# A change to a kernel

A Trainium2 kernel in raw Bass. Each change is traced through the code before it is run; then its result is given, and at the end why.

## The inputs

From the reference program:

~~~python
D_MODEL = 1024
BATCH = 1
SEQ = 512
DEPTH = 2
N_EVEN = (DEPTH + 1) // 2
N_ODD = DEPTH // 2
RMS_EPS = 1e-6
ROPE_THETA = 10000.0
Q_BLOCK = 128
GRID_W = 64
D_FF = 2816
A_HEADS = 4
A_DH = 64
A_QK = A_HEADS * 2 * A_DH
A_V = A_HEADS * 2 * A_DH
B_HEADS = 8
B_DH = 64
B_W = B_HEADS * B_DH
NA_ROWS = 8
NA_COLS = 16
C_WIDTH = 512
C_BLOCKS = 8
C_BW = C_WIDTH // C_BLOCKS
CONV_W = 4
RG_C = 8.0
D_HEADS = 8
D_NOPE = 64
D_ROPE = 32
D_VDIM = 64
D_Q_RANK = 256
D_KV_RANK = 128
EVEN_IN = 2 * A_QK + A_V + 3 * B_W
EVEN_MIX = A_V + B_W
ODD_IN = 2 * C_WIDTH + D_Q_RANK + D_KV_RANK + D_ROPE
ODD_MIX = C_WIDTH + D_HEADS * D_VDIM
kernel_name = "hybrid_diff_na_rglru_mla_encoder"
~~~

The reference program's inputs, by name, type and shape:

~~~text
x: float32 [1, 512, 1024]
ffn1_norm: float32 [2, 1024]
ffn1_wg: float32 [2, 1024, 2816]
ffn1_wu: float32 [2, 1024, 2816]
ffn1_wd: float32 [2, 2816, 1024]
mix_norm: float32 [2, 1024]
ffn2_norm: float32 [2, 1024]
ffn2_wg: float32 [2, 1024, 2816]
ffn2_wu: float32 [2, 1024, 2816]
ffn2_wd: float32 [2, 2816, 1024]
final_norm: float32 [1024]
ev_w_in: float32 [1, 1024, 3072]
ev_w_out: float32 [1, 1024, 1024]
diff_lam: float32 [1, 4, 64]
diff_subln: float32 [1, 128]
na_rpb: float32 [1, 8, 15, 31]
od_w_in: float32 [1, 1024, 1440]
od_w_out: float32 [1, 1024, 1024]
conv_w: float32 [1, 4, 512]
conv_b: float32 [1, 512]
rg_wa: float32 [1, 2, 8, 64, 64]
rg_ba: float32 [1, 2, 512]
rg_wx: float32 [1, 2, 8, 64, 64]
rg_bx: float32 [1, 2, 512]
rg_lam: float32 [1, 2, 512]
mla_gq: float32 [1, 256]
mla_gkv: float32 [1, 128]
mla_wuq: float32 [1, 256, 768]
mla_wukv: float32 [1, 128, 1024]
~~~

## The kernel

This version passes the check below. Parts that the changes do not touch are left out, as marked.

~~~python
from contextlib import ExitStack
import numpy as np
import concourse.bass as bass
from concourse import mybir
ACT = mybir.ActivationFunctionType
ALU = mybir.AluOpType
AX = mybir.AxisListType.X
F32 = mybir.dt.float32
F32R = mybir.dt.float32r
P = 128
SEQ, D, FF = 512, 1024, 2816
KD = D // P
TT = SEQ // P
NF = FF // P
PAIRS = NF // 2
UNIT = 2048
EPS = 1e-6
GRID_R, GRID_C = 8, 64
WIN = 32
WSTART = (0, 8, 24, 32)
# ... lines 21 to 26 left out
U_EVEN = FFN_UNITS
U_ODD = U_FFN[2] + FFN_UNITS
N_UNITS = 4 * FFN_UNITS + EVEN_UNITS + ODD_UNITS
NS = 3
RP = PAIRS - NS
HALF = SEQ // 2
# ... lines 33 to 35 left out
STEPS = ((0, A11, B11), (0, A12, B21), (0, S2, S2), (0, S3, S3), (0, S1, S1), (0, S4, B22), (1, A11, B11),
         (0, A22, S4), (1, S2, S2), (1, A12, B21), (1, S1, S1), (1, S3, S3), (1, S4, B22), (1, A22, S4))
N_STEP = len(STEPS)
def build_trunk(nc, xT, units, gains, consts, colvec, lamvec, rpb, ident_d, perm_d, rope_a, rope_d, masks_d, out):
    ctx = ExitStack()
    with ctx:
        def sem(name):
            return ctx.enter_context(nc.semaphore(name))
        def sb(name, shape, dt=F32, stack=ctx):
            return stack.enter_context(nc.sbuf_tensor(name, shape, dt))
        x = sb("x", [P, KD, SEQ])
        xg_mem = ExitStack()
        xgh = sb("xgh", [P, KD, SEQ], F32R, xg_mem)
        xgl = sb("xgl", [P, KD, SEQ], F32R, xg_mem)
# ... lines 50 to 54 left out
        rB = sb("rB", [P, SEQ])
# ... lines 56 to 59 left out
        ident = sb("ident", [P, P])
# ... lines 61 to 78 left out
        even_mem = ExitStack()
        oA = sb("oA", [P, 4, SEQ], F32, even_mem)
# ... lines 81 to 93 left out
        aTh = sb("aTh", [P, 2, TT, 2 * P], F32R, aT_mem)
        aTl = sb("aTl", [P, 2, TT, 2 * P], F32R, aT_mem)
        aT_mem.close()
# ... lines 97 to 102 left out
        diff_mem.close()
        qbh = sb("qbh", [P, 4, SEQ], F32R, even_mem)
        qbl = sb("qbl", [P, 4, SEQ], F32R, even_mem)
        kbh = sb("kbh", [P, 4, SEQ], F32R, even_mem)
        kbl = sb("kbl", [P, 4, SEQ], F32R, even_mem)
        vbh = sb("vbh", [P, TT, 512], F32R, even_mem)
        vbl = sb("vbl", [P, TT, 512], F32R, even_mem)
        pN = sb("pN", [P, 2, 5 * P], F32, even_mem)
        qb_mem = ExitStack()
        qb32 = sb("qb32", [P, 2, SEQ], F32, qb_mem)
        qb_mem.close()
        bTh = sb("bTh", [P, 2, 3, 2 * P], F32R, even_mem)
        bTl = sb("bTl", [P, 2, 3, 2 * P], F32R, even_mem)
        bm = sb("bm", [P, 2, 8, 8, WIN], F32, even_mem)
        sB = sqt[:, :, :].rearrange("p s (h k) -> p s h k", h=2)
        even_mem.close()
        odd_mem = ExitStack()
        ra = sb("ra", [P, 8, SEQ], F32, odd_mem)
        gc = sb("gc", [P, 4, SEQ], F32, odd_mem)
        rg_mem = ExitStack()
        u_mem = ExitStack()
        uh = sb("uh", [P, 4, SEQ], F32R, u_mem)
        ul = sb("ul", [P, 4, SEQ], F32R, u_mem)
        u_mem.close()
# ... lines 127 to 130 left out
        rg_mem.close()
# ... lines 132 to 163 left out
        ps = ctx.enter_context(nc.psum_tensor("ps", [P, 8, 512], F32))
        C_EPS, C_NLAM, C_KR = 0, 1, 2
        C_RN = 4
        C_NMX, C_SUM, C_REC, C_CF = 12, 16, 20, 24
# ... lines 168 to 170 left out
        recs = small[:, 80:88]
        V_CW, V_CB, V_BA, V_BX, V_LAM, V_GQ, V_GKV, V_SUB = 0, 16, 20, 28, 36, 44, 46, 47
        def col(c, n=1):
            return small[:, c:c + n]
# ... lines 175 to 185 left out
        w_half = sem("w_half")
# ... lines 187 to 213 left out
        def split_hi(act, c, p=0, n=UNIT):
            act.wait_ge(raw_in[c % 2], 16 * p + 16 * (c // 2 + 1))
            if c >= 2:
                act.wait_ge(w_half, 4 * p + 2 * (c - 1))
            nc.scalar.activation(wh[:, c % 2, 0:n], raw[:, c % 2, 0:n], ACT.Copy).then_inc(w_hi, 1)
        def split_lo(dve, c, p=0, n=UNIT):
            dve.wait_ge(w_hi, 2 * p + c + 1)
            nc.vector.tensor_tensor(wl[:, c % 2, 0:n], raw[:, c % 2, 0:n], wh[:, c % 2, 0:n].bitcast(F32),
                                    ALU.subtract).then_inc(w_lo, 1)
        def quarter(q):
            return slice(q * UNIT // 4, (q + 1) * UNIT // 4)
        def split_hi_part(act, c, q, nth):
# ... lines 226 to 228 left out
            ins = nc.scalar.activation(wh[:, c % 2, quarter(q)], raw[:, c % 2, quarter(q)], ACT.Copy)
            ins.then_inc(w_hi if q == 3 else w_hi_part, 1)
        def split_lo_part(pool, c, q, nth):
# ... lines 232 to 236 left out
            ins = nc.gpsimd.tensor_tensor(wl[:, c % 2, quarter(q)], raw[:, c % 2, quarter(q)],
# ... lines 238 to 242 left out
        def three(dst, lh, ll, rh, rl, first, last, onto=False):
            nc.tensor.matmul(dst, lh, rh, start=first, stop=False, skip_group_check=onto)
            nc.tensor.matmul(dst, lh, rl, start=False, stop=False, skip_group_check=onto)
            return nc.tensor.matmul(dst, ll, rh, start=False, stop=last, skip_group_check=onto)
        def block_T(pe, dst, c, m, width=P, step=256, nt=KD, m_step=P):
            s = c % 2
            for k in range(nt):
                o = k * step + m * m_step
                mm = three(dst, wh[:, s, o:o + width], wl[:, s, o:o + width],
                           xgh[:, k, :], xgl[:, k, :], k == 0, k == nt - 1)
            return mm
# ... lines 254 to 266 left out
        def finish_dve(dve, n, scale, last_unit, held=KD, split=None):
# ... lines 268 to 697 left out
        arms_done = sem("arms_done")
        rsa_done = sem("rsa_done")
        oan_done = sem("oan_done")
        mix_hi = sem("mix_hi")
        mix_lo = sem("mix_lo")
        mask_in = sem("mask_in")
        qb32_done = sem("qb32_done")
        qb_hi = sem("qb_hi")
        qb_lo = sem("qb_lo")
        vt_done = sem("vt_done")
        vb_hi = sem("vb_hi")
        vb_lo = sem("vb_lo")
# ... lines 710 to 760 left out
        STEP_SEMS = ("scores", "max", "exp", "rec", "turned", "hi", "lo", "pv")
        SN = {n: sem("n_" + n) for n in STEP_SEMS + ("scores_read", "o_hi", "o_lo")}
        SM = {n: sem("m_" + n) for n in STEP_SEMS + ("o",)}
        n_norm = sem("n_norm")
        n_norm2 = sem("n_norm2")
# ... lines 766 to 806 left out
        BE = U_EVEN
# ... lines 808 to 821 left out
        def diff_scores_pe(pe, i):
# ... lines 823 to 825 left out
            for m in range(2):
                r = slice(64 * m, 64 * m + 64)
                three(ps[:, b + m, :], qah[r, a, t * P:(t + 1) * P], qal[r, a, t * P:(t + 1) * P],
                      kah[r, a, :], kal[r, a, :], True, True).then_inc(sa_done, 1)
        def diff_max_dve(dve, i):
            b = 2 * (i % 2)
            dve.wait_ge(sa_done, 2 * i + 2)
            nc.vector.tensor_reduce(col(C_NMX + b, 2), ps[:, b:b + 2, :], AX, ALU.max,
                                    negate=True).then_inc(mxa_done, 1)
        def diff_exp_act(act, i):
            act.wait_ge(mxa_done, i + 1)
            if i >= 2:
                act.wait_ge(ta_done, i - 1)
            for m in range(2):
# ... lines 840 to 853 stand in the diff
                    diff_scores_pe(pe, i)
                j = i - 2
                if 0 <= j < 16:
# ... lines 857 to 861 left out
                    for k in range(TT):
                        mm = nc.tensor.transpose(ps[:, 4 + j % 2, k * P:(k + 1) * P],
                                                 eA[:, j % 2, 0, k * P:(k + 1) * P], ident[:, :])
# ... lines 865 to 878 left out
        def diff_act(act):
            for i in range(21):
                j = i - 2
                if 0 <= j < 16:
# ... lines 883 to 885 left out
                    nc.scalar.activation(aT_of(aTh, j), bank_of(j), ACT.Copy).then_inc(ah_done, 1)
                u = (i - 4) // 2
                if i % 2 and 0 <= u < 8:
                    act.wait_ge(pa_done, u + 1)
                    nc.scalar.activation(oA[:, u // 2, 2 * P * (u % 2):2 * P * (u % 2 + 1)],
                                         ps[:, 6 + u % 2, 0:2 * P], ACT.Copy).then_inc(oa_done, 1)
# ... lines 892 to 912 left out
        def diff_dve(dve):
            for i in range(20):
# ... lines 915 to 920 left out
                if 0 <= j < 16:
                    dve.wait_ge(ah_done, j + 1)
                    nc.vector.tensor_tensor(aT_of(aTl, j), bank_of(j), aT_of(aTh, j).bitcast(F32),
                                            ALU.subtract).then_inc(al_done, 1)
# ... lines 925 to 932 left out
        def diff_norm_act(act, a0):
            for a in (a0, a0 + 1):
                act.wait_ge(oa_done, 2 * a + 2)
                if a >= 2:
                    act.wait_ge(oan_done, a - 1)
                nc.scalar.activation(sqt[:, a % 2, :], oA[:, a, :], ACT.Square).then_inc(ssa_done, 1)
        def diff_sqrt_act(act, a0):
            for a in (a0, a0 + 1):
                act.wait_ge(asum_done, a + 1)
                nc.scalar.activation(sqt[:, a % 2, :], ps[:, 4 + a, :], ACT.Sqrt, bias=col(C_EPS),
                                     scale=1.0 / P).then_inc(arms_done, 1)
        def diff_norm_dve(dve, a):
            dve.wait_ge(arms_done, a + 1)
            nc.vector.reciprocal(sqt[:, a % 2, :], sqt[:, a % 2, :]).then_inc(rsa_done, 1)
            dve.wait_ge(rsa_done, a + 1)
            nc.vector.scalar_tensor_tensor(oA[:, a, :], oA[:, a, :], vec(V_SUB), sqt[:, a % 2, :],
                                           ALU.mult, ALU.mult).then_inc(oan_done, 1)
        def na_step(i):
            tp, h = i // 8, i % 8
            return tp, h, h // 2, slice(64 * (h % 2), 64 * (h % 2) + 64)
        def na_tile(i, t):
            tp = i // 8
            inner = t != tp
            return inner, (slice(0, 3) if inner else slice(0, 2) if tp == 0 else slice(1, 3))
        def na_probs(i, t):
# ... lines 958 to 964 stand in the diff
                pe.wait_ge(SN["scores_read"], i - 1)
            for t in range(2):
                w, q0 = WSTART[2 * tp + t], (2 * tp + t) * P
                keys = [k[rows, hp, :].rearrange("p (r c) -> p r c", r=GRID_R)[:, :, w:w + WIN]
# ... lines 969 to 1010 stand in the diff
            b, k = z // 4, z % 4
            c = BE + 12 + b // 4
            s = c % 2
            if k == 0:
# ... lines 1015 to 1020 stand in the diff
            mm = three(ps[:, 7, :], wh[:, s, o:o + P], wl[:, s, o:o + P], xgh[:, k, :], xgl[:, k, :], k == 0, k == 3)
            if k == 3:
                mm.then_inc(*((w_half, 2) if b % 4 == 3 else (wo_done, 1)))
        def wo_first_dve(dve, b):
            if b % 4 == 3:
                dve.wait_ge(w_half, 2 * (BE + 12 + b // 4 + 1))
            else:
                dve.wait_ge(wo_done, b - b // 4 + 1)
            nc.vector.tensor_tensor(x[:, b, :], ps[:, 7, :], x[:, b, :], ALU.add).then_inc(wo_read, 1)
        def wo_second_pe(pe):
            for b in range(KD):
                c = BE + 14 + b // 4
                s = c % 2
                pe.wait_ge(w_lo, c + 1)
                if b == 0:
                    pe.wait_ge(SN["lo"], 32)
                if b == 7:
                    pe.wait_ge(wo_read, 8)
                for k in range(4):
                    if b == 0:
                        pe.wait_ge(SN["o_lo"], (10, 12, 14, 16)[k])
                    o = k * 512 + (b % 4) * P
                    mm = three(ps[:, b, :], wh[:, s, o:o + P], wl[:, s, o:o + P],
                               xgh[:, 4 + k, :], xgl[:, 4 + k, :], k == 0, k == 3)
                    if b == 4 and k == 0:
# ... lines 1046 to 1052 stand in the diff
                act.wait_ge(pn_zero, 1)
            for t in range(2):
# ... lines 1055 to 1091 stand in the diff
            b = 2 * (i % 2)
            dve.wait_ge(bm_done, 2 if tp == 0 else 3 + h)
            dve.wait_ge(SN["scores"], 2 * i + 2)
# ... lines 1095 to 1148 stand in the diff
            n = heads.stop - heads.start
            rel = relb[:, heads, ::-1, w0:(w0 - WIN if w0 >= WIN else None):-1]
            mk = mask[:, kind:kind + 1, :].broadcast_to([P, 8 * n, WIN])
            nc.gpsimd.tensor_tensor(bm[:, slot, heads, :, :], rel, mk.rearrange("p (h j) c -> p h j c", h=n),
                                    ALU.add).then_inc(bm_done, 1)
        def na_pool(pool):
            pool.wait_ge(mask_in, 65 * 16)
            pool.wait_ge(al_done, 16)
            pool.wait_ge(oa_done, 8)
            nc.gpsimd.memset(pN[:, :, 0:3 * P], 0.0).then_inc(pn_zero, 1)
# ... lines 1159 to 1169 stand in the diff
                    pool.wait_ge(SN["scores_read"], j + 1)
                    bm_pool(pool, 0, 2, slice(j, j + 1))
        def mla_step(i):
            h, q0 = i // 2, 2 * P * (i % 2)
            return h, h // 2, slice(64 * (h % 2), 64 * (h % 2) + 64), q0
        def mla_bank(i):
            return 4 if i % 2 else 6
        def mla_scores_pe(pe, i, half):
            h, hp, rows, q0 = mla_step(i)
            b, v = h // 4, h % 4 // 2
            turned = slice(64, P) if h % 2 == 0 else slice(0, 64)
            nope = [(qb[rows, hp, q0:q0 + 2 * P], kb[rows, hp, :])
                    for qb, kb in ((qnh, knh), (qnh, knl), (qnl, knh))]
            rope = [(qb[turned, b, q0:q0 + 2 * P], kb[turned, v, :])
                    for qb, kb in ((qrh, krh), (qrh, krl), (qrl, krh))]
            if half == 0:
                pe.wait_ge(qn_lo, hp + 1)
                pe.wait_ge(kn_lo, hp + 1)
                pe.wait_ge(r_lo, 3 + b)
                if i >= 2:
                    pe.wait_ge(SM["exp"], 2 * (i - 1))
# ... lines 1191 to 1196 left out
            for s in range(3):
                for t in range(2):
# ... lines 1199 to 1203 left out
                    if i == 0 and half == 0 and s == 0 and t == 0:
                        mm.then_inc(w_half, 2)
        def mla_pe(pe):
            for i in range(19):
# ... lines 1208 to 1227 left out
                if 0 <= j < 16:
                    _, hp, _, _ = mla_step(j)
# ... lines 1230 to 1247 left out
        def mla_act(act):
            for i in range(20):
                j = i - 4
                if j >= 0:
                    _, hp, rows, q0 = mla_step(j)
# ... lines 1253 to 1277 left out
        def mla_max_dve(dve, i):
            b = 2 * (i % 2)
            dve.wait_ge(SM["scores"], 2 * i + 2)
            nc.vector.tensor_reduce(col(C_NMX + b, 2), ps[:, mla_bank(i):mla_bank(i) + 2, :], AX, ALU.max,
                                    negate=True).then_inc(SM["max"], 1)
        def mla_dve(dve):
            for i in range(18):
                j = i - 1
                if 0 <= j < 16:
                    rec = recs[:, 2 * (j % 2):2 * (j % 2) + 2]
# ... lines 1288 to 1304 left out
        def mla_pool(pool):
            for j in range(16):
                pool.wait_ge(SM["rec"], j + 1)
                for t in range(2):
                    rec = recs[:, 2 * (j % 2) + t:2 * (j % 2) + t + 1]
# ... lines 1310 to 1336 left out
        def even_load(act):
            act.wait_ge(x_new, 8)
            for dst, src in ((cosA, rope_a[0:P, :]), (sinA, rope_a[P:2 * P, :]), (permA, perm_d[:, 0:P])):
                act.dma_start(dst[:, :], src).then_inc(even_in, 16)
# ... lines 1341 to 1348 left out
        def even_pe(pe):
            pe.wait_ge(w_lo, BE + 1)
# ... lines 1351 to 1353 left out
            for i in range(2, 8):
# ... lines 1355 to 1358 left out
                block_T(pe, ps[:, qa_bank(i), :], c, i % 2).then_inc(w_half, 1)
# ... lines 1360 to 1363 left out
            for v in range(2):
                c = BE + 4 + v
                pe.wait_ge(w_lo, c + 1)
                for t in range(TT):
# ... lines 1368 to 1374 left out
                    if t % 2:
                        mm.then_inc(w_half, 1)
                    if v == 0 and t == 0:
                        rot_pe(pe, 7)
                if v == 0:
                    pe.wait_ge(qa_lo, 8)
# ... lines 1381 to 1409 stand in the diff
            even_load(act)
            for i in range(8):
                c = BE + i // 2
                if i % 2 == 0:
                    split_hi(act, c + 1)
# ... lines 1415 to 1417 left out
                if i == 1:
                    act.wait_ge(lam_done, 2)
                    nc.scalar.activation(col(C_LAM, 2), col(C_LAM, 2), ACT.Exp).then_inc(lam_exp, 1)
                if i >= 1:
                    qa_hi_act(act, i - 1)
            split_hi(act, BE + 5)
            qa_hi_act(act, 7)
            for v in range(2):
                c = BE + 4 + v
                if v:
                    split_hi(act, c + 1)
                for t in range(TT):
                    act.wait_ge(w_half, 2 * c + t // 2 + 1)
                    act.wait_ge(rcol_read, 1)
                    nc.scalar.activation(vah[:, t, v * 256:v * 256 + 256], ps[:, 4 + t, 0:256], ACT.Copy,
                                         scale=col(C_RN + t)).then_inc(va_hi, 1)
                if v == 0:
                    diff_exp_act(act, 0)
# ... lines 1436 to 1465 stand in the diff
            nc.scalar.activation(dst, qs[:, i % 2, :], ACT.Copy, scale=QS if i < 4 else 1.0).then_inc(qa_hi, 1)
        def even_dve(dve):
            dve.wait_ge(even_in, 64)
            nc.vector.tensor_tensor(lamp, lamb.rearrange("p (a b e) -> p a b e", a=2, b=2)[:, :, 0, :],
# ... lines 1470 to 1472 left out
            nc.vector.tensor_reduce(col(C_LAM, 2), lamp, AX, ALU.add).then_inc(lam_done, 1)
            for i in range(8):
                c = BE + i // 2
                if i % 2 == 0:
                    split_lo(dve, c + 1)
# ... lines 1478 to 1480 left out
                dve.wait_ge(w_half, 2 * c + i % 2 + 1)
                if i >= 2:
                    dve.wait_ge(qc_done, i - 1)
                nc.vector.tensor_tensor(q32[:, i % 2, :], ps[:, qa_bank(i), :], rB[:, :], ALU.mult).then_inc(q32_done, 1)
                if i >= 1:
                    qa_dve(dve, i - 1)
                if i == 3:
                    dve.wait_ge(lam_exp, 1)
                    nc.vector.scalar_tensor_tensor(col(C_NLAM), col(C_LAM + 1), -LAM_INIT, col(C_LAM),
                                                   ALU.add, ALU.subtract).then_inc(lam_done, 1)
# ... lines 1491 to 1493 left out
                    nc.vector.tensor_copy(col(C_RN, 4), ps[:, 5, 0:4]).then_inc(rcol_read, 1)
            split_lo(dve, BE + 5)
            qa_dve(dve, 7)
            for v in range(2):
                c = BE + 4 + v
                if v:
                    split_lo(dve, c + 1)
                for t in range(TT):
                    dve.wait_ge(va_hi, 4 * v + t + 1)
                    nc.vector.scalar_tensor_tensor(val[:, t, v * 256:v * 256 + 256], ps[:, 4 + t, 0:256],
                                                   col(C_RN + t), vah[:, t, v * 256:v * 256 + 256].bitcast(F32),
                                                   ALU.mult, ALU.subtract).then_inc(va_lo, 1)
                    if v == 1 and t == 0:
                        dve.wait_ge(lam_done, 4)
                        diff_rec_dve(dve, 0)
                    if v == 1 and t == 2:
                        diff_comb_dve(dve, 0)
                if v == 0:
# ... lines 1512 to 1524 stand in the diff
                elif i >= 10:
# ... lines 1526 to 1547 stand in the diff
            finish_dve(dve, 2, 1.0, BE + 15, held=4, split=BE + 16)
        def vb_lo_dve(dve, i):
# ... lines 1550 to 1556 stand in the diff
            if i >= 2:
                dve.wait_ge(qa_lo, i - 1)
            nc.vector.tensor_tensor(qs[:, i % 2, :], ps[:, 2 + i % 2, :], sinA[:, :], ALU.mult).then_inc(qs_done, 1)
            dve.wait_ge(qc_done, i + 1)
            dve.wait_ge(qs_done, i + 1)
            nc.vector.tensor_tensor(qs[:, i % 2, :], qs[:, i % 2, :], qc[:, i % 2, :], ALU.add).then_inc(qr_done, 1)
            dve.wait_ge(qa_hi, i + 1)
            hi, lo = (t_[:, i % 4, :] for t_ in ((qah, qal) if i < 4 else (kah, kal)))
            nc.vector.scalar_tensor_tensor(lo, qs[:, i % 2, :], QS if i < 4 else 1.0, hi.bitcast(F32),
                                           ALU.mult, ALU.subtract).then_inc(qa_lo, 1)
# ... lines 1567 to 1578 left out
        INB = ([(BO + i // 2, i % 2, P) for i in range(4)] + [(BO + 2, 0, P), (BO + 2, 1, P), (BO + 3, 0, P),
# ... lines 1580 to 1582 left out
        def odd_block_pe(pe, i):
            c, m, rows = INB[i]
# ... lines 1585 to 1589 left out
            block_T(pe, ps[0:rows, i % 4, :], c, m, width=rows).then_inc(w_half, 1)
# ... lines 1591 to 1674 left out
        def odd_act(act):
# ... lines 1676 to 1694 left out
            for z, n in enumerate((256, 128)):
                act.wait_ge(cs_done, 2)
                nc.scalar.activation(sqt[:, z, :], ps[:, z, :], ACT.Sqrt, bias=col(C_EPS),
                                     scale=1.0 / n).then_inc(cstd_done, 1)
            u_hi_act(3)
            for g in range(8):
                c, d = g // 2, g % 2
                for kind in range(2):
                    act.wait_ge(gate_done, 2 * g + kind + 1) if (g, kind) != (7, 1) else                         act.wait_ge(w_half, 2 * (U_GATE + 1))
                    dst = (ra, iu)[kind][:, g, :]
# ... lines 1705 to 1769 left out
            def evac(i):
                c, m, rows = INB[i]
                dst = (xcp[:, i, 1:SEQ + 1] if i < 4 else cq[:, i - 4, :] if i < 7 else kpe[:, :] if i == 7
                       else gc[:, i - 8, :])
                dve.wait_ge(w_half, 2 * c + m + 1)
                nc.vector.tensor_tensor(dst, ps[0:rows, i % 4, :], rB[0:rows, :], ALU.mult).then_inc(in_read, 1)
# ... lines 1776 to 1971 left out
        def _(pool):
# ... lines 1973 to 1981 left out
        def _(pe):
# ... lines 1983 to 1991 left out
        def _(act):
# ... lines 1993 to 2012 left out
        def _(dve):
# ... lines 2014 to 2064 left out
def window_masks():
    m = np.full((3, 16, 8, WIN), NEG, np.float32)
    for k, t in ((0, 0), (1, 1), (2, 3)):
        for c in range(16):
            lo = min(max(16 * t + c - 8, 0), GRID_C - 16) - WSTART[t]
            m[k, c, :, lo:lo + 16] = 0.0
    return m.transpose(1, 2, 0, 3).reshape(P, 3 * WIN)
def kernel(**inputs):
# ... lines 2073 to 2076 left out
    parts = []
# ... lines 2078 to 2112 left out
    arrays = {
        "xT": i["x"][0].T, "units": units, "gains": np.concatenate([channels(g) for g in norms], axis=1),
        "consts": small, "colvec": colvec, "lamvec": i["diff_lam"][0].reshape(-1), "rpb": rpb.reshape(-1),
        "ident": np.eye(P, dtype=np.float32), "perm": perm, "rope_a": rope_rows(64, P, 0),
        "rope_d": rope_rows(32, P, 0), "masks": window_masks(),
    }
    arrays = {k: np.ascontiguousarray(v) for k, v in arrays.items()}
    nc = bacc.Bacc("TRN2", target_bir_lowering=False, num_devices=1)
    args = [nc.dram_tensor("in_" + k, v.shape, mybir.dt.from_np(v.dtype), kind="ExternalInput").ap() for k, v in arrays.items()]
    args.append(nc.dram_tensor("outT", (D, SEQ), F32, kind="ExternalOutput").ap())
    build_trunk(nc, *args)
    r = run_bass_kernel_spmd(nc, [{"in_" + k: v for k, v in arrays.items()}], core_ids=[0])
    return np.ascontiguousarray(r.results[0]["outT"].T)[None]
~~~

## The check

Each version is built for the chip and then run in the instruction-level simulator with its race detector on. The run must end, and the outputs must be finite and agree with the reference within bounds. A version can fail by a data race, a semaphore race, a deadlock, NaN or inf, wrong values, a read of memory that it has not written, or a refusal by the build. The simulator fills memory that was never written with NaN and refuses most reads of bytes that still belong to an earlier tile.

## Change 1, to the kernel above

~~~diff
--- before.py
+++ after.py
@@ -840,14 +840,28 @@
                 nc.scalar.activation(eA[:, i % 2, m, :], ps[:, 2 * (i % 2) + m, :], ACT.Exp,
                                      bias=col(C_NMX + 2 * (i % 2) + m),
                                      accum_out=col(C_SUM + 2 * (i % 2) + m)).then_inc(ea_done, 1)
+        def na_bank(i):
+            return i % 2 if i < 9 else 7
+        def vt_bank(i):
+            return {8: 2, 9: 6, 10: 6, 11: 7}[i]
         def na_block_pe(pe, i):
             c = BE + 6 + i // 2
             pe.wait_ge(w_lo, c + 1)
-            if i >= 2:
+            if i >= 9:
+                pe.wait_ge(qb32_done, i)
+            elif i >= 2:
                 pe.wait_ge(qb32_done, i - 1)
             else:
                 pe.wait_ge(ea_done, 32)
-            block_T(pe, ps[:, i % 2, :], c, i % 2).then_inc(w_half, 1)
+            block_T(pe, ps[:, na_bank(i), :], c, i % 2).then_inc(w_half, 1)
+        def vt_pe(pe, i):
+            pe.wait_ge(qb32_done, i + 1)
+            if i >= 10:
+                pe.wait_ge(vb_lo, i - 8)
+            for t in range(TT):
+                mm = nc.tensor.transpose(ps[:, vt_bank(i), t * P:(t + 1) * P],
+                                         qb32[:, i % 2, t * P:(t + 1) * P], ident[:, :])
+            mm.then_inc(vt_done, 1)
         def diff_pe(pe):
             for i in range(19):
                 if 2 <= i < 16:
@@ -958,7 +972,7 @@
             return pN[:, i % 2, 0:3 * P] if na_tile(i, t)[0] else pN[:, i % 2, 3 * P:5 * P]
         def na_window(i, t):
             return pN[:, i % 2, 64:64 + 8 * WIN] if na_tile(i, t)[0] else pN[:, i % 2, 3 * P:5 * P]
-        NA_SPLITS = {3 + q: (BE + 13, q, 0) for q in range(4)} | {11 + q: (BE + 14, q, 1) for q in range(4)}
+        NA_SPLITS = {5 + q: (BE + 13, q, 0) for q in range(4)} | {11 + q: (BE + 14, q, 1) for q in range(4)}
         def na_scores_pe(pe, i):
             tp, h, hp, rows = na_step(i)
             if i >= 2:
@@ -969,42 +983,72 @@
                         for k in (kbh, kbl)]
                 q = [k[rows, hp, q0:q0 + P] for k in (qbh, qbl)]
                 three(ps[:, 4 + i % 2, t * 8 * WIN:(t + 1) * 8 * WIN], *q, *keys, True, True).then_inc(SN["scores"], 1)
+        def na_turn_pe(pe, j):
+            for t in range(2):
+                z = 2 * j + t
+                inner, kk = na_tile(j, t)
+                pe.wait_ge(n_norm2 if inner else n_norm, j + 1)
+                if z == 0:
+                    pe.wait_ge(qb32_done, 9)
+                if z == 2:
+                    pe.wait_ge(vb_lo, 1)
+                if z >= 3:
+                    pe.wait_ge(SN["lo"], z - 2)
+                for k in range(kk.stop - kk.start):
+                    mm = nc.tensor.transpose(ps[:, z % 3, k * P:(k + 1) * P],
+                                             na_probs(j, t)[:, k * P:(k + 1) * P], ident[:, :])
+                mm.then_inc(SN["turned"], 1)
+        def na_values_pe(pe, j):
+            tp, _, hp, _ = na_step(j)
+            pe.wait_ge(SN["lo"], 2 * j + 2)
+            if j == 1:
+                pe.wait_ge(vb_lo, 3)
+            if j == 2:
+                pe.wait_ge(vb_lo, 4)
+            if j >= 2:
+                pe.wait_ge(SN["o_lo"], j - 1)
+            outer = slice(0, P) if tp == 0 else slice(P, 2 * P)
+            inner = slice(P, 2 * P) if tp == 0 else slice(0, P)
+            parts = [(tp, slice(0, 2 * P)), (tp + 1, slice(0, 2 * P)), (2 - 2 * tp, inner)]
+            for n, (kk, cs) in enumerate(parts):
+                v = [k[:, tp + kk, hp * P:(hp + 1) * P] for k in (vbh, vbl)]
+                mm = three(ps[:, 3 + 3 * (j % 2), cs], *v, bTh[:, j % 2, kk, cs], bTl[:, j % 2, kk, cs], n == 0, n == 2)
+            mm.then_inc(SN["pv"], 1)
+        def na_start_pe(pe):
+            pe.wait_ge(qb_lo, 8)
+            pe.wait_ge(arms_done, 4)
+            na_scores_pe(pe, 0)
+            na_scores_pe(pe, 1)
+            vt_pe(pe, 8)
+            na_block_pe(pe, 9)
+            na_turn_pe(pe, 0)
+            na_scores_pe(pe, 2)
+            vt_pe(pe, 9)
+            na_block_pe(pe, 10)
+            na_turn_pe(pe, 1)
+            na_scores_pe(pe, 3)
+            na_values_pe(pe, 0)
+            vt_pe(pe, 10)
+            na_block_pe(pe, 11)
+            na_turn_pe(pe, 2)
+            na_scores_pe(pe, 4)
+            na_values_pe(pe, 1)
+            vt_pe(pe, 11)
+        WO_STEPS = [0, 4, 7, 10] + [10 + 2 * k for k in range(1, 12)]
+        WO_READ = (6, 8, 9, 11, 13, 15, 17, 19)
         def na_pe(pe):
-            for i in range(19):
+            for i in range(5, 19):
+                z0, z1 = WO_STEPS[i - 5], WO_STEPS[i - 4]
                 j = i - 2
-                if 0 <= j < 16:
-                    if j == 0:
-                        pe.wait_ge(qb32_done, 12)
-                        pe.wait_ge(vb_lo, 4)
-                    for t in range(2):
-                        z = 2 * j + t
-                        inner, kk = na_tile(j, t)
-                        pe.wait_ge(n_norm2 if inner else n_norm, j + 1)
-                        if z >= 3:
-                            pe.wait_ge(SN["lo"], z - 2)
-                        for k in range(kk.stop - kk.start):
-                            mm = nc.tensor.transpose(ps[:, z % 3, k * P:(k + 1) * P],
-                                                     na_probs(j, t)[:, k * P:(k + 1) * P], ident[:, :])
-                        mm.then_inc(SN["turned"], 1)
-                if 2 <= i < 16:
+                if j < 16:
+                    na_turn_pe(pe, j)
+                if i < 16:
                     na_scores_pe(pe, i)
-                if 3 <= i:
-                    wo_first_pe(pe, 2 * (i - 3))
-                j = i - 3
-                if 0 <= j < 16:
-                    tp, _, hp, _ = na_step(j)
-                    pe.wait_ge(SN["lo"], 2 * j + 2)
-                    if j >= 2:
-                        pe.wait_ge(SN["o_lo"], j - 1)
-                    outer = slice(0, P) if tp == 0 else slice(P, 2 * P)
-                    inner = slice(P, 2 * P) if tp == 0 else slice(0, P)
-                    parts = [(tp, slice(0, 2 * P)), (tp + 1, slice(0, 2 * P)), (2 - 2 * tp, inner)]
-                    for n, (kk, cs) in enumerate(parts):
-                        v = [k[:, tp + kk, hp * P:(hp + 1) * P] for k in (vbh, vbl)]
-                        mm = three(ps[:, 3 + 3 * (j % 2), cs], *v, bTh[:, j % 2, kk, cs], bTl[:, j % 2, kk, cs], n == 0, n == 2)
-                    mm.then_inc(SN["pv"], 1)
-                if 3 <= i:
-                    wo_first_pe(pe, 2 * (i - 3) + 1)
+                for z in range(z0, (z0 + z1) // 2):
+                    wo_first_pe(pe, z)
+                na_values_pe(pe, i - 3)
+                for z in range((z0 + z1) // 2, z1):
+                    wo_first_pe(pe, z)
         def grid_cols(ap, tp):
             return ap.rearrange("p (r c) -> p c r", r=GRID_R)[:, 32 * tp:32 * tp + 32, :]
         def wo_first_pe(pe, z):
@@ -1015,6 +1059,8 @@
                 pe.wait_ge(w_lo, c + 1)
                 if b:
                     pe.wait_ge(wo_read, b)
+                else:
+                    pe.wait_ge(vb_lo, 4)
             if b == 0:
                 pe.wait_ge(mix_lo, k + 1)
             o = k * 512 + (b % 4) * P
@@ -1046,7 +1092,7 @@
                         mm.then_inc(y_done, 1)
                 mm.then_inc(*((w_half, 2) if b % 4 == 3 else (y_done, 1)))
         def na_exp_act(act, i):
-            act.wait_ge(SN["max"], i + 1)
+            act.wait_ge(SN["scores_read"], i + 1)
             if i >= 2:
                 act.wait_ge(SN["turned"], 2 * (i - 1))
             if i == 0:
@@ -1055,37 +1101,33 @@
                 c = 2 * (i % 2) + t
                 nc.scalar.activation(na_window(i, t).rearrange("p (c j) -> p j c", j=8),
                                      sB[:, i % 2, t, :].rearrange("p (j c) -> p j c", j=8),
-                                     ACT.Exp, bias=col(C_NMX + c),
+                                     ACT.Exp, bias=col(C_NMX + c), scale=-1.0,
                                      accum_out=col(C_SUM + c)).then_inc(SN["exp"], 1)
+        def na_hi_act(act, j):
+            if j >= 2:
+                act.wait_ge(SN["pv"], j - 1)
+            for t in range(2):
+                z = 2 * j + t
+                kk = na_tile(j, t)[1]
+                n = kk.stop - kk.start
+                act.wait_ge(SN["turned"], z + 1)
+                nc.scalar.activation(bTh[:, j % 2, kk, t * P:(t + 1) * P],
+                                     ps[:, z % 3, 0:n * P].rearrange("p (k q) -> p k q", k=n),
+                                     ACT.Copy).then_inc(SN["hi"], 1)
+        def na_out_act(act, j):
+            tp, _, hp, rows = na_step(j)
+            act.wait_ge(SN["pv"], j + 1)
+            nc.scalar.activation(grid_cols(xgh[rows, 4 + hp, :], tp),
+                                 ps[rows, 3 + 3 * (j % 2), 0:2 * P].rearrange("p (c r) -> p c r", r=GRID_R),
+                                 ACT.Copy).then_inc(SN["o_hi"], 1)
         def na_act(act):
-            for i in range(20):
-                j = i - 2
-                if 0 <= j < 16:
-                    if j >= 2:
-                        act.wait_ge(SN["pv"], j - 1)
-                    for t in range(2):
-                        z = 2 * j + t
-                        kk = na_tile(j, t)[1]
-                        n = kk.stop - kk.start
-                        act.wait_ge(SN["turned"], z + 1)
-                        nc.scalar.activation(bTh[:, j % 2, kk, t * P:(t + 1) * P],
-                                             ps[:, z % 3, 0:n * P].rearrange("p (k q) -> p k q", k=n),
-                                             ACT.Copy).then_inc(SN["hi"], 1)
-                j = i - 4
-                if j >= 0:
-                    tp, _, hp, rows = na_step(j)
-                    act.wait_ge(SN["pv"], j + 1)
-                    nc.scalar.activation(grid_cols(xgh[rows, 4 + hp, :], tp),
-                                         ps[rows, 3 + 3 * (j % 2), 0:2 * P].rearrange("p (c r) -> p c r", r=GRID_R),
-                                         ACT.Copy).then_inc(SN["o_hi"], 1)
+            for i in range(5, 20):
+                if i < 18:
+                    na_hi_act(act, i - 2)
+                na_out_act(act, i - 4)
                 if i in NA_SPLITS:
                     split_hi_part(act, *NA_SPLITS[i])
-                if i < 4:
-                    a = i
-                    act.wait_ge(oan_done, a + 1)
-                    act.wait_ge(w_half, 2 * (BE + 12))
-                    nc.scalar.activation(xgh[:, a, :], oA[:, a, :], ACT.Copy).then_inc(mix_hi, 1)
-                if 2 <= i < 16:
+                if i < 16:
                     na_exp_act(act, i)
         def na_max_dve(dve, i):
             tp, h, _, _ = na_step(i)
@@ -1095,54 +1137,48 @@
             if i >= 2:
                 dve.wait_ge(SN["exp"], 2 * (i - 1))
             both = slice(None) if tp == 0 else slice(None, None, -1)
-            nc.vector.tensor_tensor(sB[:, i % 2, :, :], ps[:, 4 + i % 2, :].rearrange("p (s k) -> p s k", s=2),
-                                    bm[:, both, h, :, :].rearrange("p s j c -> p s (j c)"),
-                                    ALU.add).then_inc(SN["scores_read"], 1)
-            dve.wait_ge(SN["scores_read"], i + 1)
-            nc.vector.tensor_reduce(col(C_NMX + b, 2), sB[:, i % 2, :, :], AX, ALU.max,
-                                    negate=True).then_inc(SN["max"], 1)
+            if i < 2:
+                dve.wait_ge(oan_done, 3 + i)
+            biased = bm[:, both, h, :, :].rearrange("p s j c -> p s (j c)")
+            for t in range(2):
+                ins = nc.vector.tensor_tensor_reduce(sB[:, i % 2, t, :], ps[:, 4 + i % 2, 256 * t:256 * t + 256], biased[:, t, :],
+                                                     -1.0, 3.0e38, ALU.add, ALU.min, col(C_NMX + b + t))
+            ins.then_inc(SN["scores_read"], 1)
+        def na_rec_dve(dve, j):
+            rec = recs[:, 2 * (j % 2):2 * (j % 2) + 2]
+            dve.wait_ge(SN["exp"], 2 * j + 2)
+            if j >= 2:
+                dve.wait_ge(n_norm2, j - 1)
+                dve.wait_ge(n_norm, j - 1)
+            nc.vector.reciprocal(rec, col(C_SUM + 2 * (j % 2), 2)).then_inc(SN["rec"], 1)
+        def na_lo_dve(dve, j):
+            for t in range(2):
+                z = 2 * j + t
+                kk = na_tile(j, t)[1]
+                n = kk.stop - kk.start
+                dve.wait_ge(SN["hi"], z + 1)
+                nc.vector.tensor_tensor(bTl[:, j % 2, kk, t * P:(t + 1) * P],
+                                        ps[:, z % 3, 0:n * P].rearrange("p (k q) -> p k q", k=n),
+                                        bTh[:, j % 2, kk, t * P:(t + 1) * P].bitcast(F32),
+                                        ALU.subtract).then_inc(SN["lo"], 1)
+        def na_out_dve(dve, j):
+            tp, _, hp, rows = na_step(j)
+            dve.wait_ge(SN["o_hi"], j + 1)
+            nc.vector.tensor_tensor(grid_cols(xgl[rows, 4 + hp, :], tp),
+                                    ps[rows, 3 + 3 * (j % 2), 0:2 * P].rearrange("p (c r) -> p c r", r=GRID_R),
+                                    grid_cols(xgh[rows, 4 + hp, :], tp).bitcast(F32),
+                                    ALU.subtract).then_inc(SN["o_lo"], 1)
         def na_dve(dve):
-            for i in range(20):
-                if i >= 5 and i % 2:
-                    wo_first_dve(dve, (i - 5) // 2)
-                j = i - 1
-                if 0 <= j < 16:
-                    rec = recs[:, 2 * (j % 2):2 * (j % 2) + 2]
-                    t = j // 8
-                    dve.wait_ge(SN["exp"], 2 * j + 2)
-                    if j >= 2:
-                        dve.wait_ge(n_norm2, j - 1)
-                        dve.wait_ge(n_norm, j - 1)
-                    nc.vector.reciprocal(rec, col(C_SUM + 2 * (j % 2), 2)).then_inc(SN["rec"], 1)
-                    dve.wait_ge(SN["rec"], j + 1)
-                    nc.vector.tensor_scalar(na_window(j, t), na_window(j, t), rec[:, t:t + 1], None,
-                                            ALU.mult).then_inc(n_norm, 1)
-                if 2 <= i < 16:
+            for i in range(5, 20):
+                if i in WO_READ:
+                    wo_first_dve(dve, WO_READ.index(i))
+                if i < 17:
+                    na_rec_dve(dve, i - 1)
+                if i < 16:
                     na_max_dve(dve, i)
-                j = i - 2
-                if 0 <= j < 16:
-                    for t in range(2):
-                        z = 2 * j + t
-                        kk = na_tile(j, t)[1]
-                        n = kk.stop - kk.start
-                        dve.wait_ge(SN["hi"], z + 1)
-                        nc.vector.tensor_tensor(bTl[:, j % 2, kk, t * P:(t + 1) * P],
-                                                ps[:, z % 3, 0:n * P].rearrange("p (k q) -> p k q", k=n),
-                                                bTh[:, j % 2, kk, t * P:(t + 1) * P].bitcast(F32),
-                                                ALU.subtract).then_inc(SN["lo"], 1)
-                j = i - 4
-                if j >= 0:
-                    tp, _, hp, rows = na_step(j)
-                    dve.wait_ge(SN["o_hi"], j + 1)
-                    nc.vector.tensor_tensor(grid_cols(xgl[rows, 4 + hp, :], tp),
-                                            ps[rows, 3 + 3 * (j % 2), 0:2 * P].rearrange("p (c r) -> p c r", r=GRID_R),
-                                            grid_cols(xgh[rows, 4 + hp, :], tp).bitcast(F32),
-                                            ALU.subtract).then_inc(SN["o_lo"], 1)
-                if 1 <= i < 5:
-                    a = i - 1
-                    dve.wait_ge(mix_hi, a + 1)
-                    nc.vector.tensor_tensor(xgl[:, a, :], oA[:, a, :], xgh[:, a, :].bitcast(F32),
-                                            ALU.subtract).then_inc(mix_lo, 1)
+                if i < 18:
+                    na_lo_dve(dve, i - 2)
+                na_out_dve(dve, i - 4)
         def bm_pool(pool, slot, kind, heads):
             t = (0, 1, 3)[kind]
             w0 = 47 - (WSTART[t] - 16 * t + 16)
@@ -1159,11 +1195,11 @@
             bm_pool(pool, 0, 0, slice(0, 8))
             bm_pool(pool, 1, 1, slice(0, 8))
             for j in range(16):
-                t = 1 - j // 8
                 pool.wait_ge(SN["rec"], j + 1)
-                nc.gpsimd.tensor_tensor(na_window(j, t), na_window(j, t),
-                                        recs[:, 2 * (j % 2) + t:2 * (j % 2) + t + 1].broadcast_to([P, 8 * WIN]),
-                                        ALU.mult).then_inc(n_norm2, 1)
+                for t in range(2):
+                    nc.gpsimd.tensor_tensor(na_window(j, t), na_window(j, t),
+                                            recs[:, 2 * (j % 2) + t:2 * (j % 2) + t + 1].broadcast_to([P, 8 * WIN]),
+                                            ALU.mult).then_inc(n_norm2 if na_tile(j, t)[0] else n_norm, 1)
                 if j in NA_SPLITS:
                     split_lo_part(pool, *NA_SPLITS[j])
                 if j < 8:
@@ -1381,29 +1417,15 @@
                     diff_scores_pe(pe, 0)
                     diff_scores_pe(pe, 1)
             diff_pe(pe)
-            for i in range(1, 13):
-                if i < 12:
-                    na_block_pe(pe, i)
-                if i == 10:
-                    pe.wait_ge(qb_lo, 8)
-                    pe.wait_ge(arms_done, 4)
-                    na_scores_pe(pe, 0)
-                    na_scores_pe(pe, 1)
-                if i in (2, 3, 6, 7):
-                    a = (2, 3, 6, 7).index(i)
-                    if i == 2:
+            for i in range(1, 9):
+                na_block_pe(pe, i)
+                if i in (1, 2, 5, 6):
+                    a = (1, 2, 5, 6).index(i)
+                    if i == 1:
                         pe.wait_ge(al_done, 16)
                         pe.wait_ge(oa_done, 8)
                     diff_norm_pe(pe, a)
-                j = i - 1
-                if j >= 8:
-                    pe.wait_ge(qb32_done, j + 1)
-                    if j >= 10:
-                        pe.wait_ge(vb_lo, j - 9)
-                    for t in range(TT):
-                        mm = nc.tensor.transpose(ps[:, 2 + j % 2, t * P:(t + 1) * P],
-                                                 qb32[:, j % 2, t * P:(t + 1) * P], ident[:, :])
-                    mm.then_inc(vt_done, 1)
+            na_start_pe(pe)
             na_pe(pe)
             wo_second_pe(pe)
         def even_act(act):
@@ -1436,30 +1458,45 @@
                     diff_exp_act(act, 1)
             diff_act(act)
             diff_norm_act(act, 0)
-            for i in range(12):
+            for i in range(8):
                 c = BE + 6 + i // 2
                 if i and i % 2 == 0:
                     split_hi(act, c + 1)
-                if i in (4, 8):
-                    diff_sqrt_act(act, i // 2 - 2)
-                if i == 6:
+                if i in (3, 7):
+                    diff_sqrt_act(act, i // 2 - 1)
+                if i == 5:
                     diff_norm_act(act, 2)
-                if i == 11:
-                    na_exp_act(act, 0)
-                    na_exp_act(act, 1)
-                if i < 8:
-                    dst = (qbh if i < 4 else kbh)[:, i % 4, :]
-                    act.wait_ge(qb32_done, i + 1)
-                    nc.scalar.activation(dst, qb32[:, i % 2, :], ACT.Copy).then_inc(qb_hi, 1)
-                else:
-                    f = i - 8
-                    act.wait_ge(vt_done, f + 1)
-                    nc.scalar.activation(vbh[:, :, f * P:(f + 1) * P],
-                                         ps[:, 2 + i % 2, :].rearrange("p (t f) -> p t f", t=TT),
-                                         ACT.Copy).then_inc(vb_hi, 1)
+                dst = (qbh if i < 4 else kbh)[:, i % 4, :]
+                act.wait_ge(qb32_done, i + 1)
+                nc.scalar.activation(dst, qb32[:, i % 2, :], ACT.Copy).then_inc(qb_hi, 1)
+            split_hi(act, BE + 11)
+            vb_hi_act(act, 8)
+            na_exp_act(act, 0)
+            na_exp_act(act, 1)
+            na_hi_act(act, 0)
+            na_exp_act(act, 2)
+            split_hi(act, BE + 12)
+            vb_hi_act(act, 9)
+            na_hi_act(act, 1)
+            na_exp_act(act, 3)
+            vb_hi_act(act, 10)
+            na_hi_act(act, 2)
+            na_exp_act(act, 4)
+            for a in range(4):
+                act.wait_ge(oan_done, a + 1)
+                act.wait_ge(w_half, 2 * (BE + 12))
+                nc.scalar.activation(xgh[:, a, :], oA[:, a, :], ACT.Copy).then_inc(mix_hi, 1)
+            vb_hi_act(act, 11)
+            na_out_act(act, 0)
             na_act(act)
             split_hi(act, BE + 15)
             finish_act(act, 2, BE + 15, held=4, split=BE + 16)
+        def vb_hi_act(act, i):
+            f = i - 8
+            act.wait_ge(vt_done, f + 1)
+            nc.scalar.activation(vbh[:, :, f * P:(f + 1) * P],
+                                 ps[:, vt_bank(i), :].rearrange("p (t f) -> p t f", t=TT),
+                                 ACT.Copy).then_inc(vb_hi, 1)
         def qa_hi_act(act, i):
             dst = (qah if i < 4 else kah)[:, i % 4, :]
             act.wait_ge(qr_done, i + 1)
@@ -1512,13 +1549,8 @@
                     diff_max_dve(dve, 0)
                     diff_max_dve(dve, 1)
             diff_dve(dve)
-            for i in range(12):
+            def evac(i):
                 c = BE + 6 + i // 2
-                if i and i % 2 == 0:
-                    split_lo(dve, c + 1)
-                if i == 11:
-                    na_max_dve(dve, 0)
-                    na_max_dve(dve, 1)
                 dve.wait_ge(w_half, 2 * c + i % 2 + 1)
                 if 2 <= i < 10:
                     dve.wait_ge(qb_lo, i - 1)
@@ -1526,22 +1558,49 @@
                     dve.wait_ge(vt_done, i - 9)
                 if i < 4 or i >= 8:
                     nc.vector.scalar_tensor_tensor(qb32[:, i % 2, :].rearrange("p (c r) -> p r c", r=GRID_R),
-                                                   ps[:, i % 2, :].rearrange("p (r c) -> p r c", r=GRID_R),
+                                                   ps[:, na_bank(i), :].rearrange("p (r c) -> p r c", r=GRID_R),
                                                    QS if i < 4 else 1.0,
                                                    rB[:, :].rearrange("p (r c) -> p r c", r=GRID_R),
                                                    ALU.mult, ALU.mult).then_inc(qb32_done, 1)
                 else:
-                    nc.vector.tensor_tensor(qb32[:, i % 2, :], ps[:, i % 2, :], rB[:, :],
+                    nc.vector.tensor_tensor(qb32[:, i % 2, :], ps[:, na_bank(i), :], rB[:, :],
                                             ALU.mult).then_inc(qb32_done, 1)
-                if i < 8:
-                    dve.wait_ge(qb_hi, i + 1)
-                    hi, lo = (t_[:, i % 4, :] for t_ in ((qbh, qbl) if i < 4 else (kbh, kbl)))
-                    nc.vector.tensor_tensor(lo, qb32[:, i % 2, :], hi.bitcast(F32), ALU.subtract).then_inc(qb_lo, 1)
-                if i in (4, 5, 8, 9):
-                    diff_norm_dve(dve, (4, 5, 8, 9).index(i))
-                if i >= 9:
-                    vb_lo_dve(dve, i - 1)
+            for i in range(8):
+                if i and i % 2 == 0:
+                    split_lo(dve, BE + 7 + i // 2)
+                evac(i)
+                dve.wait_ge(qb_hi, i + 1)
+                hi, lo = (t_[:, i % 4, :] for t_ in ((qbh, qbl) if i < 4 else (kbh, kbl)))
+                nc.vector.tensor_tensor(lo, qb32[:, i % 2, :], hi.bitcast(F32), ALU.subtract).then_inc(qb_lo, 1)
+                for a in {3: (0,), 4: (1,), 7: (2, 3)}.get(i, ()):
+                    diff_norm_dve(dve, a)
+            split_lo(dve, BE + 11)
+            evac(8)
+            na_max_dve(dve, 0)
+            na_max_dve(dve, 1)
+            vb_lo_dve(dve, 8)
+            na_rec_dve(dve, 0)
+            na_rec_dve(dve, 1)
+            evac(9)
+            na_max_dve(dve, 2)
+            na_lo_dve(dve, 0)
+            split_lo(dve, BE + 12)
+            vb_lo_dve(dve, 9)
+            evac(10)
+            na_rec_dve(dve, 2)
+            na_max_dve(dve, 3)
+            na_lo_dve(dve, 1)
+            vb_lo_dve(dve, 10)
+            evac(11)
+            na_rec_dve(dve, 3)
+            na_max_dve(dve, 4)
+            na_lo_dve(dve, 2)
+            for a in range(4):
+                dve.wait_ge(mix_hi, a + 1)
+                nc.vector.tensor_tensor(xgl[:, a, :], oA[:, a, :], xgh[:, a, :].bitcast(F32),
+                                        ALU.subtract).then_inc(mix_lo, 1)
             vb_lo_dve(dve, 11)
+            na_out_dve(dve, 0)
             na_dve(dve)
             dve.wait_ge(w_lo, BE + 15)
             split_lo(dve, BE + 15)
@@ -1550,7 +1609,7 @@
             f = i - 8
             dve.wait_ge(vb_hi, f + 1)
             nc.vector.tensor_tensor(vbl[:, :, f * P:(f + 1) * P],
-                                    ps[:, 2 + i % 2, :].rearrange("p (t f) -> p t f", t=TT),
+                                    ps[:, vt_bank(i), :].rearrange("p (t f) -> p t f", t=TT),
                                     vbh[:, :, f * P:(f + 1) * P].bitcast(F32), ALU.subtract).then_inc(vb_lo, 1)
         def qa_dve(dve, i):
             dve.wait_ge(rot_done, i + 1)
~~~

### Trace

1. Hunks in order.
 - `na_bank`/`vt_bank`: value blocks 9 to 11 move to PSUM bank 7; value transposes use banks 2, 6, 6, 7.
 - `NA_SPLITS`: the first four keys become 5 to 8.
 - PE: `na_turn_pe`, `na_values_pe`, `na_start_pe` interleave attention steps 0 to 4 with value blocks 9 to 11; `na_pe` runs from i = 5 with `WO_STEPS`; the old waits at `j == 0` are gone.
 - `wo_first_pe`: new `vb_lo` 4 wait for b = 0.
 - ACT: exp takes `scale=-1.0` and waits on `scores_read`; new order of `vb_hi_act`, `na_hi_act`, exps and mix splits.
 - DVE: `tensor_tensor_reduce` replaces add plus max; `evac`, `na_rec_dve`, `na_lo_dve`, `na_out_dve`; `WO_READ`.
 - Pool: both windows are normalised there.
 - `vb_lo_dve`: bank from `vt_bank`.

2. Sign of the fused max. `-1.0, 3.0e38, ALU.add, ALU.min` reads as out = -(score + bias) and accumulator = min = -max. Exp then computes `-1.0 * sB + C_NMX` = score - max. Only t = 1 carries `scores_read`; the Trainium skill gives VectorE as strict FIFO, so t = 0 is ahead of it. `sB` is `sqt`; slot i was last read by the norm of a = 2 + i, and `oan_done, 3 + i` closes that. One input is PSUM and one SBUF, which is legal. How the builder lays out those arguments is not printed.

3. PSUM banks at the start. Scores 0 and 1 use banks 4 and 5, freed by `arms_done, 4`. Block 8 is in bank 0 and z = 0 waits `qb32_done, 9`. Transpose 8 is in bank 2 and z = 2 waits `vb_lo, 1`. Blocks 9, 10, 11 share bank 7 and wait `qb32_done, i`, so each previous evacuation is finished. Transpose 10 into bank 6 waits `vb_lo, 2`; values 1 into bank 6 waits `vb_lo, 3`; transpose 11 into bank 7 waits `qb32_done, 12`; `wo_first_pe` at b = 0 waits `vb_lo, 4`. All bank handovers are closed.

4. Deadlock, first trips. DVE: evac 8, max 0, max 1, `vb_lo_dve(8)`, rec 0, rec 1, evac 9, max 2. PE: scores 0, 1, transpose 8, block 9, turn 0, scores 2. Turn 0 needs `n_norm` and `n_norm2` at 1, which Pool gives after `rec` 1; rec 0 needs exp at 2, reached in ACT after `vb_hi_act(8)`. Max 2 needs scores at 6, which follow turn 0. No cycle appears.
 Middle, i = 7: z = 8 waits `wo_read` 2, which DVE gives at i = 8 (`WO_READ[1]`), after z = 7 of the same PE trip raised `wo_done` to 2. DVE i = 7 needs scores 16 and turned 12, both issued before z = 7. Closed.
 Last: `WO_STEPS[14]` = 32, so all 32 z run, and `WO_READ` ends at 19 with eight entries. Closed.

5. Removed waits. The old `na_pe` had, before the first turn,
 `pe.wait_ge(qb32_done, 12)` and `pe.wait_ge(vb_lo, 4)`.
 That meant no probability was turned, so no `bTh` or `bTl` was written, until every use of `qb32` was over. Question: did those waits guard more than PSUM and `vbh`? The allocations answer:
 `qb_mem = ExitStack()`, `qb32 = sb("qb32", [P, 2, SEQ], F32, qb_mem)`, `qb_mem.close()`, then `bTh = sb("bTh", [P, 2, 3, 2 * P], F32R, even_mem)`.
 `qb32` is released at once and `bTh` is the next allocation. The language's context manager deallocates on exit, and the construction has no use except to put `bTh` over `qb32`. No hunk alters these lines.

6. Bytes, counted from the shared base. `qb32` holds 2 x 512 x 4 = 4096 bytes: slot 0 at 0 to 2047, slot 1 at 2048 to 4095. `bTh` holds 2 x 3 x 256 x 4 = 6144 bytes: slot 0 at 0 to 3071, slot 1 at 3072 to 6143. So `bTh` slot 0 covers all of `qb32` slot 0 and half of slot 1, and the start of `bTh` slot 1 covers the rest. `bTl` follows at 6144 and `bm` at 12288, both clear of it, so Pool's early write of `bm` is harmless.

7. Order of `na_hi_act(0)` against `qb32`. It writes `bTh[:, 0, kk, t * P:(t + 1) * P]`. For t = 1, kk is 0 to 2: bytes 512 to 1023, 1536 to 2047 and 2560 to 3071. The last run lies in `qb32` slot 1. Its only wait is `turned` 1 and 2, since `if j >= 2` skips the `pv` wait. Turned 2 follows `n_norm2` 1 and `qb32_done` 9.
 Evac 9 writes `qb32[:, 1, :]`. DVE issues it after rec 1, waiting on block 9's `w_half` and on `qb_lo` 8. Turn 0 needs only Pool's work after rec 0. Nothing orders evac 9 against ACT's write of bytes 2560 to 3071: evac 9 waits on neither `turned` nor `hi`, and ACT does not wait for `qb32_done` 10. `vt_pe(9)` then reads slot 1 on PE after scores 2, with no wait on `hi`, so it is unordered with ACT's write as well. Both pairs are cross-engine accesses to the same bytes.

8. Consequence beyond the race. Evac 10 writes `qb32[:, 0, :]`, bytes 0 to 2047, and DVE issues it after `na_lo_dve(0)`, so after `hi` 2. PE runs `na_values_pe(pe, 0)` after turn 1, which needs `n_norm` 2 only. Rec 1 already supplies that, so values 0 may read `bTh[:, 0, kk, cs]` before, during or after evac 10. The waits of values 0 are `lo` 2 and, through turn 1, `vb_lo` 1; neither names `qb32_done` 11. That is another unordered pair. Later `na_hi_act(1)` writes slot 1 from byte 3072, inside `qb32` slot 1, and evac 11 writes the same slot afterwards, while values 1 reads `bTh` slot 1.

9. Remaining places. Pool: `na_window` is 256 wide in both cases, each j adds one to each of `n_norm` and `n_norm2`, and `rec` j >= 2 waits both at j - 1. Mix splits: `w_half, 2 * (BE + 12)` means blocks 10 and 11 are done before `xgh` is overwritten. Pool's part splits at j = 5 follow `rec` 6, later than DVE's split of BE + 12. The interior waits of `split_hi_part` are left out and not needed here.

10. Weighing. Signs, banks and wait cycles hold. The shared storage of `qb32` and `bTh` was protected because the first turn came behind transpose 11 and its `qb32_done` 12 wait, and now attention step 0 writes `bTh` while value blocks 9 to 11 still pass through `qb32`. The first meeting is ACT's `na_hi_act(0)` against evac 9 and transpose 9, with no semaphore between them. Wrong values would follow on many schedules, but the race detector should report the unordered accesses first. The forecast is a data race.

Verdict before the run: it fails with a data race (chance of passing: 4 in 100).

### Result

The version failed with a data race.

~~~text
RaceCondition: Single-core race (core 0)
WRITE(bTh) without proper synchronization with prior op WRITE(qb32) which is DVE instruction #548, but this WRITE is only synchronized with DVE instructions through #546.
Prior Instruction I-11502 : DVE TensorScalarPtr wait:S[qb_lo]>=8 out=[dt.float32@qb32_set+512:[[1024, 128], [1, 8], [8, 64]]] in=[dt.float32@ps_set+3584:[[4096, 128], [1, 512]], 1, dt.float32@rB_set:[[512, 128], [1, 512]]] op0=AluOpType.mult reverse0=False op1=AluOpType.mult reverse1=False apply_transpose=False is_tensor_scalar_addr=False is_scalar_tensor_tensor=True is_tensor_tensor_scan=False negate_second_output=False  update:S[qb32_done]++1
Current Instruction I-8590 : ACT Activation wait:S[n_turned]>=2 out=[dt.float32r@bTh_set+128:[[1536, 128], [256, 3], [1, 128]]] in=[dt.float32@ps_set+512:[[4096, 128], [1, 384]], 0, 1, 0] func=ActivationFunctionType.Copy  update:S[n_hi]++1
~~~

## Trying a fix

Step 7 found this: DVE #548, writing `qb32` at +512 behind `qb_lo` 8, is evac 9; ACT's write of `bTh` at +128 behind `n_turned` 2 is `na_hi_act(0)`, t = 1. `qb32` needs bytes first written after transpose 11; the last four heads of `bm` slot 1 fit.

~~~diff
--- before.py
+++ after.py
@@ -109,9 +109,10 @@
         vbl = sb("vbl", [P, TT, 512], F32R, even_mem)
         pN = sb("pN", [P, 2, 5 * P], F32, even_mem)
+        bTh = sb("bTh", [P, 2, 3, 2 * P], F32R, even_mem)
+        bTl = sb("bTl", [P, 2, 3, 2 * P], F32R, even_mem)
         qb_mem = ExitStack()
+        bm_head = sb("bm_head", [P, 12, 8, WIN], F32, qb_mem)
         qb32 = sb("qb32", [P, 2, SEQ], F32, qb_mem)
         qb_mem.close()
-        bTh = sb("bTh", [P, 2, 3, 2 * P], F32R, even_mem)
-        bTl = sb("bTl", [P, 2, 3, 2 * P], F32R, even_mem)
         bm = sb("bm", [P, 2, 8, 8, WIN], F32, even_mem)
         sB = sqt[:, :, :].rearrange("p s (h k) -> p s h k", h=2)
@@ -1133,5 +1134,5 @@
             tp, h, _, _ = na_step(i)
             b = 2 * (i % 2)
-            dve.wait_ge(bm_done, 2 if tp == 0 else 3 + h)
+            dve.wait_ge(bm_done, 4 + h if tp else 2 if h < 4 else 6)
             dve.wait_ge(SN["scores"], 2 * i + 2)
             if i >= 2:
@@ -1194,6 +1195,9 @@
             nc.gpsimd.memset(pN[:, :, 0:3 * P], 0.0).then_inc(pn_zero, 1)
             bm_pool(pool, 0, 0, slice(0, 8))
-            bm_pool(pool, 1, 1, slice(0, 8))
+            bm_pool(pool, 1, 1, slice(0, 4))
             for j in range(16):
+                if j == 3:
+                    pool.wait_ge(vt_done, 4)
+                    bm_pool(pool, 1, 1, slice(4, 8))
                 pool.wait_ge(SN["rec"], j + 1)
                 for t in range(2):
@@ -1553,4 +1557,6 @@
                 c = BE + 6 + i // 2
                 dve.wait_ge(w_half, 2 * c + i % 2 + 1)
+                if i == 0:
+                    dve.wait_ge(oa_done, 8)
                 if 2 <= i < 10:
                     dve.wait_ge(qb_lo, i - 1)
~~~

`bTh` no longer shares bytes with `qb32`; `vt_done` 4 orders the late `bm` fill behind every use of `qb32`. Peak space stays unchanged. `bm_done` reaches 11, with 6 marking the late fill. `na_max_dve(4)` waits for transpose 11, whose inputs precede it on DVE, so no cycle appears. Left-out uses of `bm` or a hidden second fault remain the risks. Chance of passing: 77 in 100.

The patched version passed the check.

The pass confirms that the reported pair and the other meetings of `qb32` with `bTh` are gone; it was not run on a chip. The patch cures the fault, but `na_max_dve(4)` now waits behind transpose 11, an order that change 1 did not have. That `qb32` "needs bytes first written after transpose 11" is too strong: storage of its own would do. `oa_done` 8 rests on left-out allocations; neither it nor the `bm` split was tested alone.

## Why change 1 failed

Two names that share bytes need an order between their uses wherever one of the two writes, and between engines a semaphore must give it, directly or through a chain of waits; the code's closed allocation makes them share, and the message applies the rule. In the passing kernel the first turn waited for `qb32_done` 12 and `vb_lo` 4, so `qb32` was finished first. The Trainium skill's architecture page calls unsynchronised engine access to one memory a real hazard, so a chip could transpose or multiply overwritten data (not run).

The trace in hindsight. Steps 5 to 7 decided it.

Step 8 says turn 1 "needs `n_norm` 2 only". It also needs `n_norm2` 2, `vb_lo` 1 and `lo` 1. Since `na_lo_dve(0)` precedes evac 10 on DVE, the unordered pair of evac 10 and values 0 still stands.

Step 5 inferred the overlay from the allocation order; the message confirms it. The further pairs of step 8 were not reported, and the patched version lacks them because `qb32` shares no bytes with `bTh`. It shares bytes with the last four heads of `bm` slot 1 instead, so the early write of `bm`, which step 6 rightly calls harmless in change 1, had to be split.

Step 2 left the argument layout of `tensor_tensor_reduce` open; the patched version keeps those lines, which settles it for the simulator.

To carry over. When a change starts a later phase earlier and drops its opening wait, check whether any buffer that phase writes shares storage, through a closed allocation, with one still in use. The dropped wait may have guarded those bytes as well as the operands it names.
